# A change to a kernel

A Trainium2 kernel in raw Bass. Each change is traced through the code before it is run; then its result is given, and at the end why.

## The inputs

From the reference program:

~~~python
D_MODEL = 2048
BATCH = 1
SEQ = 256
DEPTH = 1
CHUNK = 64
Q_BLOCK = 128
D_MIX = D_MODEL
HGRN_WIDTH = D_MIX // 2
HGRN_DK = 128
HGRN_HEADS = HGRN_WIDTH // HGRN_DK
HGRN_DV = HGRN_WIDTH // HGRN_HEADS
FOX_WIDTH = D_MIX - HGRN_WIDTH
FOX_HEAD_DIM = 128
FOX_HEADS = FOX_WIDTH // FOX_HEAD_DIM
D_FF = ((8 * D_MODEL // 3 + 255) // 256) * 256
CONV_WIDTH = 3
EPS = 1e-6
FOX_GATE_BIAS_OFFSET = 2.0
IN_SIZES = (HGRN_HEADS * HGRN_DK, HGRN_HEADS * HGRN_DK, HGRN_WIDTH, HGRN_WIDTH,
            FOX_WIDTH, FOX_WIDTH, FOX_WIDTH, FOX_HEADS)
D_IN = sum(IN_SIZES)
DEPTH_2 = 2
N_MEM = 256
N_A_LAYERS = DEPTH_2 // 2
N_B_LAYERS = DEPTH_2 - N_A_LAYERS
HEAD_DIM = 128
MIX_WIDTH = D_MODEL
MEM_HEADS = 4
MEM_WIDTH = MEM_HEADS * HEAD_DIM
BRANCH_WIDTH = MIX_WIDTH - MEM_WIDTH
POOL_WINDOWS = (2, 4, 8, 16)
N_POOL_GROUPS = len(POOL_WINDOWS)
POOL_GROUP = BRANCH_WIDTH // N_POOL_GROUPS
MOBA_HEADS = BRANCH_WIDTH // HEAD_DIM
MOBA_BLOCK = 256
MOBA_TOPK = 3
Q_CHUNK = 64
def setup_inputs(seed=0):
    out = dict(first_inputs(seed))
    for name, value in second_inputs(seed + 1).items():
        if name != "x":
            out[name + "_2"] = value
    return out
def setup_inputs(seed=0):
    import zlib
    import numpy as np
    out = dict(_drawn_inputs(seed))
    spreads = {}
    factors = {'norm1_gain': 2.711,
     'hgrn_norm_gain': 6.517,
     'fox_gate_bias': 3.856,
     'norm2_gain': 4.063,
     'ffn_conv_b': 6.037,
     'final_norm_gain': 2.738,
     'mem_2': 3.74,
     'w_mem_kv_2': 3.602,
     'pool_scale_2': 8.0}
    for name, (base, spread) in spreads.items():
        noise = np.random.default_rng([zlib.crc32(name.encode()), seed]).standard_normal(out[name].shape)
        drawn = base * np.exp(spread * noise) if base else spread * noise
        out[name] = __import__('jax').numpy.asarray(drawn.astype(out[name].dtype))
    for name, factor in factors.items():
        out[name] = (out[name] * factor).astype(out[name].dtype)
    return out
~~~

## The kernel

This version passes the check below. Parts that the changes do not touch are left out, as marked.

~~~python
import concourse.bass as bass
from concourse import mybir
from contextlib import ExitStack
F32 = mybir.dt.float32
F32R = mybir.dt.float32r
U32 = mybir.dt.uint32
ALU = mybir.AluOpType
ACT = mybir.ActivationFunctionType
AX = mybir.AxisListType
P = 128
TOK = 256
TT = TOK // P
D = 2048
KT = D // P
HG = 1024
HH = HG // P
CHUNK = 64
NCH = TOK // CHUNK
DFF = 5632
FB = DFF // P
HB = FB // 2
BR = 1536
BB = BR // P
MH = 4
# ... lines 25 to 30 left out
SCALE = float(P) ** -0.5
NEG = -1e30
SLOT = 2048
RAWS = 4
RINGS = 3
# ... lines 36 to 39 left out
        self.source, self.mats, self.form, self.rhs = source, mats, form, rhs
        self.tile0, self.chunk0 = first
        self.end = (self.tile0 + chunks * tpc, self.chunk0 + chunks)
def program(nc, A):
    ctx = ExitStack()
    with ctx:
        def sb(name, shape, dt=F32):
            return ctx.enter_context(nc.sbuf_tensor(name, shape, dt))
        def sem(name):
            return ctx.enter_context(nc.semaphore(name))
        ident = sb("ident", [P, P])
        meanw = sb("meanw", [P, P])
# ... lines 52 to 54 left out
        scanmask = sb("scanmask", [P, TOK])
        colv = sb("colv", [P, 321])
        convp = sb("convp", [P, FB, 4])
        epsr = sb("epsr", [P, 1])
        epsl = sb("epsl", [P, 1])
        one1 = sb("one1", [P, 1])
        invcnt = sb("invcnt", [P, PAD])
        lb = sb("lb", [P, HH])
        omlb = sb("omlb", [P, HH])
        lbt = sb("lbt", [P, 4, HH])
        decay = sb("decay", [P, HH, NCH])
# ... lines 66 to 69 left out
        fbias = sb("fbias", [P, 1])
        fwraw = sb("fwraw", [P, KT, HH])
        base = (nc.sbuf_base + 31) // 32 * 32
        ctx.enter_context(nc.sbuf_tensor("fence", [P, 200 * 256], F32))
        K = 1024
        def at(name, kib, shape, dt=F32):
            return nc.alloc_sbuf_tensor_at(name, shape, dt, offset=base + int(kib * K))
        raw = at("raw", 0, [P, RAWS, SLOT])
        hl_ring = at("hl_ring", 32, [P, RINGS, 2, SLOT], F32R)
        hi, lo = hl_ring[:, :, 0, :], hl_ring[:, :, 1, :]
        xres = at("xres", 96, [P, KT, TOK])
        ahl = at("ahl", 112, [P, KT, 2, TOK], F32R)
        ah, al = ahl[:, :, 0, :], ahl[:, :, 1, :]
        scr = at("scr", 112, [P, 4, SLOT])
        arena = at("arena", 144, [P, 7, SLOT])
        memtok = at("memtok", 112, [P, TT, D])
        xtok = at("xtok", 128, [P, TT, D])
# ... lines 87 to 92 stand in the diff
        fwlo = at("fwlo", 184, [P, KT, P], F32R)
        ringscr = at("ringscr", 80, [P, 2 * SLOT])
        hhl = at("hhl", 144, [P, HB, 2, TOK], F32R)
        hh, hl = hhl[:, :, 0, :], hhl[:, :, 1, :]
# ... lines 97 to 100 left out
        phl = at("pooledhl", 176, [P, BB, 2, TOK], F32R)
# ... lines 102 to 105 left out
        ablk = flat.rearrange("p (b t) -> p b t", t=TOK)
        sflat = scr[:, :, :].rearrange("p s n -> p (s n)")
        sblk = sflat.rearrange("p (b t) -> p b t", t=TOK)
        rflat = arena[:, :, :]
        G = ctx.enter_context(nc.psum_tensor("G", [P, 4, 512], F32))
        SB = ctx.enter_context(nc.psum_tensor("SB", [P, 2, 512], F32))
        TB = ctx.enter_context(nc.psum_tensor("TB", [P, 512], F32))
        OB = ctx.enter_context(nc.psum_tensor("OB", [P, 512], F32))
        XP = [SB[:, 0, :], SB[:, 1, :], TB[:, :], OB[:, :]]
        memkv = nc.dram_tensor("memkv_scratch", (2, P, SLOT), F32, kind="Internal").ap()
        raw_loaded = [sem(f"raw_loaded{s}") for s in range(RAWS)]
        hi_ready, lo_ready, tile_used = sem("hi_ready"), sem("lo_ready"), sem("tile_used")
# ... lines 118 to 121 left out
        mem_loaded = [sem(f"mem_loaded{q}") for q in range(4)]
        vec_t, vec_ready = sem("vec_t"), sem("vec_ready")
        in_t, mem_hi, mem_lo, x_ready = sem("in_t"), sem("mem_hi"), sem("mem_lo"), sem("x_ready")
        lb_chain = sem("lb_chain")
        lb_exp = sem("lb_exp")
        stored, reloaded, out_stored = sem("stored"), sem("reloaded"), sem("out_stored")
        n_mean, n_xc, n_sq, n_stat = sem("n_mean"), sem("n_xc"), sem("n_sq"), sem("n_stat")
        n_ln, n_rstd, n_y, n_b, n_hi, n_lo = (sem("n_ln"), sem("n_rstd"), sem("n_y"), sem("n_b"),
# ... lines 130 to 136 stand in the diff
        r_sq, r_stat, r_ln, r_rstd, r_seq, r_hi, r_lo = (sem("r_sq"), sem("r_stat"), sem("r_ln"), sem("r_rstd"),
                                                  sem("r_seq"), sem("r_hi"), sem("r_lo"))
        conv_c, conv_1, conv_2, conv_s, h_hi, h_lo = (
            sem("conv_c"), sem("conv_1"), sem("conv_2"), sem("conv_s"), sem("h_hi"), sem("h_lo"))
        s_sc, s_mx, s_exp, s_inv, s_p, s_t, s_tc, s_o, s_tmp, s_hi, s_lo = (
            sem("s_scores"), sem("s_max"), sem("s_exp"), sem("s_inv"), sem("s_probs"), sem("s_probsT"),
            sem("s_probsT_sb"), sem("s_out"), sem("s_out_sb"), sem("s_out_hi"), sem("s_out_lo"))
        silu_done, p_seq, p_hi, p_lo = sem("silu_done"), sem("p_seq"), sem("p_hi"), sem("p_lo")
        pm_h, pm_l = sem("pm_hi"), sem("pm_lo")
        o_t, o_sb = sem("o_t"), sem("o_sb")
        q_scaled = sem("q_scaled")
        a_val, a_hi, a_lo = sem("a_value"), sem("a_hi"), sem("a_lo")
        n_sumx, n_sums = sem("n_sumx"), sem("n_sums")
        b_val, b_hi, b_lo = sem("b_value"), sem("b_hi"), sem("b_lo")
        half_added, gate_sum, up_sum, up_mul, pool_sum = (sem("half_added"), sem("gate_sum"), sem("up_sum"),
# ... lines 152 to 161 stand in the diff
            def source(c, t):
                n0 = half * HB * P + (c // 2) * 256
                return (vu if c % 2 else vg)[:, t * 8:t * 8 + 8, n0:n0 + 256]
# ... lines 165 to 170 left out
                return v[:, k:k + HB // 2, n0:n0 + P]
            return source
# ... lines 173 to 180 stand in the diff
        def full_source(w, col):
            v = kview(w)
            def source(c, t):
                return v[:, 4 * t:4 * t + 4, col + c * 512:col + (c + 1) * 512]
# ... lines 185 to 190 left out
        phases, tiles = {}, []
        at_ = [(0, 0)]
        def add(name, chunks, source, rhs, form="A", tpc=2, size=SLOT, mats=std_mats):
# ... lines 194 to 208 stand in the diff
        add("in0_branch", 6, std(A["w_in_2"][0], 0), act_ops)
        add("in0_gate", 6, std(A["w_in_2"][0], BR), act_ops)
        add("in0", 4, std(A["w_in_2"][0], 2 * BR), act_ops)
        add("pool", 6, pool_source, pool_ops, size=PG * P, mats=pool_mats)
# ... lines 213 to 243 left out
        def cut_phase(eng, act, name, evict, between=None):
            p = phases[name]
            for c in range(p.chunks):
                for t in range(p.tpc):
                    m = c * p.tpc + t
                    split(eng, act, p.tile0 + m + 2)
                    if between is not None:
                        between(m)
                evict(c)
        def no_evict(c):
            pass
        def pe_phase(eng, name, between=None, norm=None, halves=None):
            p = phases[name]
            xhl = p.rhs
            for c in range(p.chunks):
                pair = (p.chunk0 + c) % 2
                for t in range(p.tpc):
                    m = c * p.tpc + t
                    n = p.tile0 + m
                    s = n % RINGS
                    eng.wait_ge(lo_ready, n + 1)
                    if norm is not None and c == 0:
                        eng.wait_ge(n_lo, 4 * norm + 2 + 2 * t)
                    if halves is not None and c == 0:
                        for ready, count in halves[t]:
                            eng.wait_ge(ready, count)
                    if t == 0 and p.chunk0 + c >= 2:
                        eng.wait_ge(pair_free[pair], (p.chunk0 + c) // 2)
                    if name.startswith("down") and c == 0 and t < 2:
                        eng.wait_ge(h_lo, HB // 2 * int(name[-1]) + (6 if t == 0 else 11))
                    last = None
                    for b, ks, width, col, first, final in p.mats(c, t):
                        bank = 2 * pair + b
                        for q, (kt, k) in enumerate(ks):
# ... lines 278 to 296 stand in the diff
        def fold(eng, dst, pair):
            g = G[:, 2 * pair:2 * pair + 2, :].rearrange("p b (h t) -> p b t h", h=2)
            return eng.tensor_reduce(dst, g, AX.X, ALU.add)
        def pair_of(p, c):
            return (p.chunk0 + c) % 2
        def chunk_wait(eng, p, c):
            eng.wait_ge(tile_used, p.tile0 + (c + 1) * p.tpc)
        def left(ins, p, c):
            ins.then_inc(pair_free[pair_of(p, c)], 1)
        def left_wait(eng, p, c):
            eng.wait_ge(pair_free[pair_of(p, c)], (p.chunk0 + c) // 2 + 1)
        def copy_evict(eng, name, block0):
            p = phases[name]
            def evict(c):
                chunk_wait(eng, p, c)
                left(fold(eng, ablk[:, block0 + 2 * c:block0 + 2 * c + 2, :], pair_of(p, c)), p, c)
            return evict
# ... lines 314 to 322 left out
        def full_evict(eng, name, dst):
            p = phases[name]
            def evict(c):
                chunk_wait(eng, p, c)
                g = 2 * pair_of(p, c)
                left(eng.activation(dst[:, :, c * 512:(c + 1) * 512], G[:, g:g + 2, :], ACT.Copy), p, c)
            return evict
        def residual_evict(eng, name, alpha=None, norm=None):
            p = phases[name]
            def evict(c):
# ... lines 333 to 343 left out
                if c % 2 and norm is not None:
                    q = c // 2
                    left_wait(eng, p, c - 1)
                    left_wait(eng, p, c)
                    if norm >= 3:
                        sum_quarter(eng, quarter(xres, q), q, n_sumx)
                    else:
                        eng.wait_ge(n_sq, q + (4 * norm + 1))
                        sum_quarter(eng, quarter(SQUARES[norm], q), q, n_sums)
            return evict
        def phase_over(eng, name):
# ... lines 355 to 362 stand in the diff
        def quarter(t, q):
            return t[:, 4 * q:4 * q + 4, :]
        def pe_norm(eng, u):
            if u >= 3:
                for q in range(4):
                    eng.wait_ge(n_sumx, 4 * (u - 3) + q + 1)
                    last = eng.matmul(OB[:, 0:TOK], meanw[:, :], part[:, q, :], start=q == 0, stop=q == 3)
                last.then_inc(n_mean, 1)
# ... lines 371 to 399 left out
        def act_norm_out(eng, u, split=True, quarters=(0, 4)):
# ... lines 401 to 415 left out
        def dve_norm(eng, u, split=True, quarters=(0, 5)):
# ... lines 417 to 434 left out
        class Heads:
            def __init__(self, first, n, q, k, v, causal, out0, probs, gate=None, forget=False, cut=0):
# ... lines 437 to 442 left out
                    probs, probst = probs[:, 0:1024], probs[:, 1024:2048]
                self.p = [probs[:, 0:512].rearrange("p (a b) -> p a b", a=2),
# ... lines 445 to 451 stand in the diff
                if h < H.n:
                    g = H.first + h
# ... lines 454 to 490 left out
        def act_heads(eng, H, first=0, end=None):
            for step in range(first, H.n + 2 if end is None else end):
                h = step
                if h < H.n:
                    g = H.first + h
                    eng.wait_ge(s_mx, g + 1)
                    if h >= 2:
                        eng.wait_ge(s_t, g - 1)
                    for qt in range(TT):
                        nk = P * (qt + 1) if H.causal else TOK
                        ins = eng.activation(H.p[h % 2][:, qt, 0:nk], SB[:, g % 2, qt * TOK:qt * TOK + nk], ACT.Exp,
                                             bias=nmax[:, g % 2, qt:qt + 1], accum_out=psumr[:, g % 2, qt:qt + 1])
                    ins.then_inc(s_exp, 1)
                h = step - 1
                if 0 <= h < H.n:
                    g = H.first + h
                    eng.wait_ge(s_t, g + 1)
                    if h >= 2:
                        eng.wait_ge(s_o, g - 1)
                    n = 384 if H.causal else 512
                    eng.activation(H.t[h % 2][:, 0:n], TB[:, 0:n], ACT.Copy).then_inc(s_tc, 1)
                h = step - 2
                if 0 <= h < H.n:
                    g = H.first + h
                    if H.out0 is None:
                        continue
                    eng.wait_ge(s_tmp, g + 1)
                    eng.activation(ah[:, H.out0 + h, :], rstd[:, :], ACT.Copy).then_inc(s_hi, 1)
        def dve_heads(eng, H, first=0, end=None):
# ... lines 520 to 565 left out
        slot_tok = lambda s, n: rflat[:, s, :].rearrange("p (a n) -> p a n", a=2)
        fox = Heads(0, HH, lambda h: ablk[:, 32 + h, :], lambda h: ablk[:, 40 + h, :], tok_v(slot_tok(6, HG)),
                    True, None, ringscr[:, 0:SLOT], forget=True)
# ... lines 569 to 577 left out
        moba = Heads(12, BB, lambda h: ablk[:, 24 + h, :], lambda h: ablk[:, h, :], tok_v(vshared),
                     True, None, flat[:, 48 * TOK:48 * TOK + SLOT])
        W = PAD + TOK
        pads = [flat[:, 24 * TOK + b * PG * W:24 * TOK + (b + 1) * PG * W].rearrange("p (a t) -> p a t", a=PG)
# ... lines 582 to 596 stand in the diff
            for q in range(4):
                for j in range(TT):
                    sp.dma_start(memtok[:, j, q * 512:(q + 1) * 512],
                                 A["mem"][j * P:(j + 1) * P, q * 512:(q + 1) * 512]).then_inc(mem_loaded[q], 16)
# ... lines 601 to 616 left out
            def link(ins):
                count[0] += 1
                ins.then_inc(pool_seq, 1)
                pool.wait_ge(pool_seq, count[0])
# ... lines 621 to 657 left out
        def _(pe):
# ... lines 659 to 690 left out
            for v, n in enumerate((124, 105, 88)):
                last = pe.transpose(XP[0][:, v * P:v * P + n], vrows[0:n, v, :], ident[0:n, 0:n])
            last.then_inc(vec_t, 1)
            pe.wait_ge(x_ready, 8)
            pe_phase(pe, "mem_v0")
# ... lines 696 to 717 stand in the diff
                        last = pe.transpose(bank[:, 256 + t * P:256 + (t + 1) * P], head(KE, h)[:, c], ident[:, :])
                    last.then_inc(r_a, 1)
                h = step - 1
                if 0 <= h < HH:
                    pe.wait_ge(r_kt, h + 1)
                    if h >= 1:
# ... lines 724 to 730 stand in the diff
                if 0 <= h < HH:
                    pe.wait_ge(r_state, 3 * (h + 1))
                    pe.wait_ge(r_attn, h + 2)
# ... lines 734 to 757 stand in the diff
                pe_phase(pe, f"down{half}")
            pe_norm(pe, 2)
            for n in ("in0_branch", "in0_gate", "in0"):
                pe_phase(pe, n, norm=2)
# ... lines 762 to 791 left out
        def _(act):
# ... lines 793 to 813 left out
            act.activation(lbt[:, 2:4, :], lbt[:, 0:2, :], ACT.Exp).then_inc(lb_exp, 1)
# ... lines 815 to 817 left out
            cut_phase(act, True, "mem_k1", no_evict)
            act_norm_out(act, 0, quarters=(1, 3))
            cut_phase(act, True, "mem_v1", no_evict)
            act_norm_out(act, 0, quarters=(3, 4))
# ... lines 822 to 881 stand in the diff
            act_norm_out(act, 1)
            def ffn_evict(name):
                b0 = int(name[-1]) * (HB // 2)
                def evict(c):
                    i, n = c // 2, c // 2 + b0
                    if c % 2 == 0:
                        act.wait_ge(gate_sum, n + 1)
                        for b in range(2):
                            f = 2 * n + b
                            act.activation(cbuf[:, b, :], gsum[:, b, :], ACT.Identity, scale=convp[:, f, 2:3],
                                           bias=convp[:, f, 3:4]).then_inc(conv_c, 1)
# ... lines 893 to 953 left out
        def _(dve):
            counts = {}
            def link(sm, ins):
                key = sm.name
                counts[key] = counts.get(key, 0) + 1
                ins.then_inc(sm, 1)
                dve.wait_ge(sm, counts[key])
# ... lines 961 to 999 left out
            dve_norm(dve, 0, quarters=(1, 3))
            cut_phase(dve, False, "mem_v1", kv_evict("mem_v1", True))
# ... lines 1002 to 1053 stand in the diff
                    if h >= 2:
# ... lines 1055 to 1086 stand in the diff
                p = phases[name]
                b0 = int(name[-1]) * (HB // 2)
                def evict(c):
# ... lines 1090 to 1225 left out
~~~

## The check

Each version is built for the chip and then run in the instruction-level simulator with its race detector on. The run must end, and the outputs must be finite and agree with the reference within bounds. A version can fail by a data race, a semaphore race, a deadlock, NaN or inf, wrong values, a read of memory that it has not written, or a refusal by the build. The simulator fills memory that was never written with NaN and refuses most reads of bytes that still belong to an earlier tile.

## Change 1, to the kernel above

~~~diff
--- before.py
+++ after.py
@@ -87,6 +87,10 @@
         memhl = at("memhl", 144, [P, KT, 2, TOK], F32R)
         memh, meml = memhl[:, :, 0, :], memhl[:, :, 1, :]
         normt = at("normt", 176, [P, KT, TOK])
+        normx = at("normx", 80, [P, KT, TOK])
+        fox_hi = at("fox_hi", 160, [P, HH, TOK], F32R)
+        fox_lo = at("fox_lo", 176, [P, HH, TOK], F32R)
+        fox_span = at("fox_span", 160, [P, 3, HH, TOK], F32R)
         vrows = at("vrows", 184, [P, 3, P])
         stage = at("stage", 192, [P, SLOT])
         fwhi = at("fwhi", 176, [P, KT, P], F32R)
@@ -130,7 +134,7 @@
                                               sem("n_hi"), sem("n_lo"))
         fw_loaded, fb_loaded, fw_hi, fw_lo = sem("fw_loaded"), sem("fb_loaded"), sem("fw_hi"), sem("fw_lo")
         fg_done, fg_seq, fg_act, fw_zero = sem("fg_done"), sem("fg_seq"), sem("fg_act"), sem("fw_zero")
-        f_hi, f_lo = sem("f_hi"), sem("f_lo")
+        f_hi, f_lo, g_silu = sem("f_hi"), sem("f_lo"), sem("g_silu")
         g_sig, g_seq, g_ln, g_act = sem("g_sig"), sem("g_seq"), sem("g_ln"), sem("g_act")
         r_a, r_kt, r_attn, r_kv, r_state, r_o, r_oev = (sem("r_a"), sem("r_kt"), sem("r_attn"),
                                                        sem("r_kv"), sem("r_state"), sem("r_o"), sem("r_oev"))
@@ -152,10 +156,10 @@
                                                           sem("up_mul"), sem("pool_sum"))
         def kview(w):
             return w.rearrange("(t p) n -> p t n", p=P)
-        def std(w, col):
+        def std(w, col, halves=(0, 1)):
             v = kview(w)
             def source(c, t):
-                return v[:, t * 8:t * 8 + 8, col + c * 256:col + (c + 1) * 256]
+                return v[:, halves[t] * 8:halves[t] * 8 + 8, col + c * 256:col + (c + 1) * 256]
             return source
         def ffn_source(half):
             vg, vu = kview(A["w_ffn_gate"]), kview(A["w_ffn_up"])
@@ -173,8 +177,10 @@
         def pool_source(c, t):
             b = 2 * c + t
             return A["pool_w"][b // PG].rearrange("(t p) n -> p t n", p=P)[:, :, (b % PG) * P:(b % PG + 1) * P]
-        def std_mats(c, t):
-            return [(b, [(k, t * 8 + k) for k in range(8)], 256, b * P, t == 0, t == 1) for b in (0, 1)]
+        def std_mats(c, t, halves=(0, 1)):
+            return [(b, [(k, halves[t] * 8 + k) for k in range(8)], 256, b * P, t == 0, t == 1) for b in (0, 1)]
+        def turned_mats(c, t):
+            return std_mats(c, t, (1, 0))
         def down_mats(c, t):
             n = HB // 2
             return [(t // 2, [(k, (t % 2) * n + k) for k in range(n)], P, 0, t % 2 == 0, t % 2 == 1)]
@@ -194,15 +200,22 @@
             p = phases[name] = Phase(name, chunks, tpc, size, source, mats, form, rhs, at_[0])
             at_[0] = p.end
             tiles.extend((p, c, t) for c in range(chunks) for t in range(tpc))
-        mem_ops, act_ops, h_ops, pool_ops = memhl, ahl, hhl, phl
+        def pairs(hl):
+            return lambda k: hl[:, k, :, :]
+        def mixed(k):
+            return ahl[:, k, :, :] if k < HH else fox_span[:, 0:3:2, k - HH, :]
+        mem_ops, act_ops, h_ops, pool_ops = pairs(memhl), pairs(ahl), pairs(hhl), pairs(phl)
         for l in range(2):
             add(f"mem_k{l}", 2, std(A["w_mem_kv"][l], 0), mem_ops)
             add(f"mem_v{l}", 2, std(A["w_mem_kv"][l], 512), mem_ops, form="B")
-        add("in_qf", 8, std(A["w_in"], 0), act_ops)
+        add("in_f", 4, std(A["w_in"], HG), act_ops)
+        add("in_q", 4, std(A["w_in"], 0), act_ops)
         add("in_i", 2, full_source(A["w_in"], 2 * HG), act_ops, form="F", tpc=4, mats=full_mats)
-        add("in_gqk", 12, std(A["w_in"], 3 * HG), act_ops)
+        add("in_fk", 4, std(A["w_in"], 5 * HG), act_ops)
+        add("in_fq", 4, std(A["w_in"], 4 * HG), act_ops)
         add("in_v", 2, full_source(A["w_in"], 6 * HG), act_ops, form="F", tpc=4, mats=full_mats)
-        add("out", 8, std(A["w_out"], 0), act_ops)
+        add("in_g", 4, std(A["w_in"], 3 * HG), act_ops)
+        add("out", 8, std(A["w_out"], 0, (1, 0)), mixed, mats=turned_mats)
         for half in range(2):
             add(f"ffn{half}", HB, ffn_source(half), act_ops)
             add(f"down{half}", 8, down_source(half), h_ops, tpc=4, size=HB // 2 * P, mats=down_mats)
@@ -278,19 +291,19 @@
                             st, sp = first and q == 0, final and q == len(ks) - 1
                             if p.form == "A":
                                 w = slice(kt * width + col, kt * width + col + P)
-                                eng.matmul(G[:, bank, :], hi[:, s, w], xhl[:, k, :, :], start=st, stop=False)
-                                last = eng.matmul(G[:, bank, 0:TOK], lo[:, s, w], xhl[:, k, 0, :], start=False, stop=sp)
+                                eng.matmul(G[:, bank, :], hi[:, s, w], xhl(k), start=st, stop=False)
+                                last = eng.matmul(G[:, bank, 0:TOK], lo[:, s, w], xhl(k)[:, 0, :], start=False, stop=sp)
                             elif p.form == "F":
                                 w = slice(kt * width, (kt + 1) * width)
                                 tok = slice(b * P, (b + 1) * P)
-                                eng.matmul(G[:, bank, :], xhl[:, k, 0, tok], hi[:, s, w], start=st, stop=False)
-                                eng.matmul(G[:, bank, :], xhl[:, k, 0, tok], lo[:, s, w], start=False, stop=False)
-                                last = eng.matmul(G[:, bank, :], xhl[:, k, 1, tok], hi[:, s, w], start=False, stop=sp)
+                                eng.matmul(G[:, bank, :], xhl(k)[:, 0, tok], hi[:, s, w], start=st, stop=False)
+                                eng.matmul(G[:, bank, :], xhl(k)[:, 0, tok], lo[:, s, w], start=False, stop=False)
+                                last = eng.matmul(G[:, bank, :], xhl(k)[:, 1, tok], hi[:, s, w], start=False, stop=sp)
                             else:
                                 w = slice(kt * width, (kt + 1) * width)
                                 tok = slice(b * P, (b + 1) * P)
-                                eng.matmul(G[:, bank, :], xhl[:, k, 0, tok], hl_ring[:, s, :, w], start=st, stop=False)
-                                last = eng.matmul(G[:, bank, 0:TOK], xhl[:, k, 1, tok], hi[:, s, w], start=False, stop=sp)
+                                eng.matmul(G[:, bank, :], xhl(k)[:, 0, tok], hl_ring[:, s, :, w], start=st, stop=False)
+                                last = eng.matmul(G[:, bank, 0:TOK], xhl(k)[:, 1, tok], hi[:, s, w], start=False, stop=sp)
                     last.then_inc(tile_used, 1)
                     if between is not None:
                         between(m)
@@ -355,8 +368,8 @@
             p = phases[name]
             left_wait(eng, p, p.chunks - 2)
             left_wait(eng, p, p.chunks - 1)
-        NORMS = {0: (0, None, normt), 1: (16, None, normt), 2: (32, None, xres), 3: (48, 80, xres), 4: (64, 96, xres)}
-        SQUARES = {0: normt, 1: normt, 2: sblk, 3: normt, 4: normt}
+        NORMS = {0: (0, None, normt), 1: (16, None, normx), 2: (32, None, xres), 3: (48, 80, xres), 4: (64, 96, xres)}
+        SQUARES = {0: normt, 1: normx, 2: sblk, 3: normt, 4: normt}
         part = ablk[:, 52:56, :]
         def sum_quarter(eng, src, q, sm):
             eng.tensor_reduce(part[:, q, :], src.rearrange("p k t -> p t k"), AX.X, ALU.add).then_inc(sm, 1)
@@ -445,7 +458,8 @@
                           probs[:, 512:1024].rearrange("p (a b) -> p a b", a=2)]
                 self.t = [probst[:, 0:512], probst[:, 512:1024]]
         rblk = ringscr[:, :].rearrange("p (b t) -> p b t", t=TOK)
-        fcT, fcN, fx, fe, ones = (rblk[:, 8 + b, :] for b in range(5))
+        fcT, fcN = (rblk[:, 8 + b, :] for b in range(2))
+        fx, fe, ones, fabs = (ablk[:, 24 + b, :] for b in range(4))
         def pe_heads(eng, H, first=0, end=None):
             for step in range(first, H.n + 2 if end is None else end):
                 h = step
@@ -582,15 +596,14 @@
                 for b in range(2)]
         def pool_out(g):
             return pads[g % 2][:, :, PAD:W]
-        T = [scr[:, s, :] for s in range(4)]
+        T0, KD, B = ringscr[:, 0:SLOT], ringscr[:, SLOT:2 * SLOT], rflat[:, 6, :]
         V_TOK = slot_tok(2, HG)
         def head(t, h):
             return t[:, h * TOK:(h + 1) * TOK]
-        attn_sb = [T[0][:, 256 * b:256 * b + 256] for b in range(2)]
-        kend_sb = [T[0][:, 512 + 384 * b:896 + 384 * b] for b in range(2)]
-        state = [T[0][:, 1280 + 384 * b:1664 + 384 * b].rearrange("p (a b) -> p a b", a=3) for b in range(2)]
+        attn_sb = [T0[:, 256 * b:256 * b + 256] for b in range(2)]
+        kend_sb = [T0[:, 512 + 384 * b:896 + 384 * b] for b in range(2)]
+        state = [T0[:, 1280 + 384 * b:1664 + 384 * b].rearrange("p (a b) -> p a b", a=3) for b in range(2)]
         QD, KE, GS, OUT = rflat[:, 0, :], rflat[:, 1, :], rflat[:, 3, :], rflat[:, 0, :]
-        KD = T[3]
         block = ctx.enter_context(nc.Block())
         @block.sync
         def _(sp):
@@ -696,22 +709,21 @@
             pe_norm(pe, 0)
             for n in ("mem_k1", "mem_v1"):
                 pe_phase(pe, n)
-            pe_phase(pe, "in_qf", norm=0)
+            pe_phase(pe, "in_f", norm=0)
+            pe_phase(pe, "in_q")
             pe.wait_ge(fw_lo, 1)
             for k in range(KT):
                 for r, (l_, r_) in enumerate(((fwhi[:, k, :], ah[:, k, :]), (fwhi[:, k, :], al[:, k, :]),
                                               (fwlo[:, k, :], ah[:, k, :]))):
                     last = pe.matmul(TB[:, 0:TOK], l_, r_, start=k == 0 and r == 0, stop=k == KT - 1 and r == 2)
             last.then_inc(fg_done, 1)
-            for n in ("in_i", "in_gqk", "in_v"):
-                pe_phase(pe, n)
-            phase_over(pe, "in_v")
+            pe_phase(pe, "in_i")
             def recur(step):
                 h = step
                 if h < HH:
                     if h >= 2:
                         pe.wait_ge(r_attn, h)
-                    bank = G[:, h % 2, :]
+                    bank = SB[:, h % 2, :]
                     for t in range(TT):
                         c = slice(t * P, (t + 1) * P)
                         pe.matmul(bank[:, t * P:(t + 1) * P], head(KD, h)[:, c], head(QD, h)[:, c], start=True, stop=True)
@@ -724,7 +736,7 @@
                         pe.wait_ge(r_state, 3 * h)
                     for n in range(NCH - 1):
                         c = (0, 2, 1)[n] * P
-                        last = pe.matmul(G[:, 2, n * P:(n + 1) * P], kend_sb[h % 2][:, c:c + P],
+                        last = pe.matmul(TB[:, n * P:(n + 1) * P], kend_sb[h % 2][:, c:c + P],
                                          V_TOK[:, n // 2, h * P:(h + 1) * P], start=True, stop=True)
                     last.then_inc(r_kv, 1)
                 h = step - 2
@@ -734,24 +746,45 @@
                     if h >= 1:
                         pe.wait_ge(r_oev, h)
                     for t in range(TT):
-                        pe.matmul(G[:, 3, t * P:(t + 1) * P], V_TOK[:, t, h * P:(h + 1) * P],
+                        pe.matmul(OB[:, t * P:(t + 1) * P], V_TOK[:, t, h * P:(h + 1) * P],
                                   attn_sb[h % 2][:, t * P:(t + 1) * P], start=True, stop=False)
                         for n in range(max(1, 2 * t), 2 * t + 2):
                             c = slice(n * CHUNK, (n + 1) * CHUNK)
-                            last = pe.matmul(G[:, 3, c], state[h % 2][:, n - 1, :], head(QD, h)[:, c],
+                            last = pe.matmul(OB[:, c], state[h % 2][:, n - 1, :], head(QD, h)[:, c],
                                              start=False, stop=n % 2 == 1)
                     last.then_inc(r_o, 1)
-            pe.wait_ge(fg_seq, 7)
-            pe_heads(pe, fox, 0, 4)
-            pe.wait_ge(r_attn, 1)
-            for step in range(HH + 2):
-                pe_heads(pe, fox, 4 + step, min(5 + step, HH + 2))
-                recur(step)
-            for b in range(4):
-                pe.wait_ge(r_sq, 2 * (b + 1))
-                pe.matmul(G[:, b, :], meanw[:, :], rflat[:, 1, b * 512:(b + 1) * 512], start=True, stop=True)\
-                    .then_inc(r_stat, 1)
-            pe_phase(pe, "out", halves=(((r_lo, 4),), ((f_lo, 1),)))
+            def beside_fk(m):
+                if m == 0:
+                    pe.wait_ge(r_attn, 1)
+                    pe.wait_ge(fg_seq, 1)
+                    left_wait(pe, phases["in_i"], 1)
+                recur(m)
+            def beside_fq(m):
+                if m < 2:
+                    recur(8 + m)
+                if m == 3:
+                    pe.wait_ge(r_oev, HH)
+                    for b in range(4):
+                        pe.wait_ge(r_sq, 2 * (b + 1))
+                        pe.matmul(XP[b], meanw[:, :], KE[:, b * 512:(b + 1) * 512], start=True, stop=True)\
+                            .then_inc(r_stat, 1)
+            def beside_v(m):
+                if m == 4:
+                    pe.wait_ge(r_ln, 4)
+                    pe.wait_ge(fg_seq, 7)
+                    left_wait(pe, phases["in_v"], 0)
+                if m >= 4:
+                    pe_heads(pe, fox, m - 4, m - 3)
+            def beside_g(m):
+                if m == 0:
+                    left_wait(pe, phases["in_v"], 1)
+                if m < 6:
+                    pe_heads(pe, fox, 4 + m, 5 + m)
+            pe_phase(pe, "in_fk", between=beside_fk)
+            pe_phase(pe, "in_fq", between=beside_fq)
+            pe_phase(pe, "in_v", between=beside_v)
+            pe_phase(pe, "in_g", between=beside_g)
+            pe_phase(pe, "out", halves=(((f_lo, 2),), ((r_lo, 4),)))
             pe_norm(pe, 1)
             for half in range(2):
                 pe_phase(pe, f"ffn{half}", norm=1)
@@ -822,60 +855,92 @@
             act.wait_ge(fw_loaded, 16)
             act.wait_ge(fw_zero, 2)
             act.activation(fwhi[:, :, 0:HH], fwraw[:, :, :], ACT.Copy).then_inc(fw_hi, 1)
-            cut_phase(act, True, "in_qf", no_evict)
-            phase_over(act, "in_qf")
-            act.activation(rflat[:, 1, :], rflat[:, 1, :], ACT.Sigmoid).then_inc(g_sig, 1)
-            cut_phase(act, True, "in_i", full_evict(act, "in_i", V_TOK))
-            cut_phase(act, True, "in_gqk", no_evict)
-            phase_over(act, "in_gqk")
-            act.activation(GS, GS, ACT.Silu).then_inc(g_act, 1)
-            act.wait_ge(stored, 32)
-            cut_phase(act, True, "in_v", full_evict(act, "in_v", slot_tok(6, HG)))
-            phase_over(act, "in_v")
-            act.wait_ge(fg_seq, 2)
-            act.activation(fe, fcT, ACT.Exp, scale=-1.0).then_inc(fg_act, 1)
-            act.wait_ge(fg_act, 1)
-            act.activation(fe, fe, ACT.Ln, bias=one1[:, 0:1]).then_inc(fg_act, 1)
-            act.wait_ge(g_seq, 1)
-            act.activation(T[0], rflat[:, 1, :], ACT.Ln).then_inc(g_act, 1)
-            act_heads(act, fox, 0, 1)
-            act.wait_ge(g_seq, 10)
-            act.activation(T[0], T[2], ACT.Exp).then_inc(g_act, 1)
-            act_heads(act, fox, 1, 2)
-            act.wait_ge(g_seq, 12)
-            act.activation(T[0], T[2], ACT.Exp, scale=-1.0).then_inc(g_act, 1)
-            act_heads(act, fox, 2, 3)
-            act.wait_ge(g_seq, 14)
-            act.activation(T[0], T[0], ACT.Exp).then_inc(g_act, 1)
-            act_heads(act, fox, 3, 4)
-            for step in range(HH + 2):
-                act_heads(act, fox, 4 + step, min(5 + step, HH + 2))
+            cut_phase(act, True, "in_f", no_evict)
+            def beside_q(m):
+                if m == 0:
+                    phase_over(act, "in_f")
+                    act.activation(rflat[:, 1, :], rflat[:, 1, :], ACT.Sigmoid).then_inc(g_sig, 1)
+                if m == 2:
+                    act.wait_ge(g_seq, 1)
+                    act.activation(T0, rflat[:, 1, :], ACT.Ln).then_inc(g_act, 1)
+                if m == 5:
+                    act.wait_ge(g_seq, 10)
+                    act.activation(T0, B, ACT.Exp).then_inc(g_act, 1)
+            i_values = full_evict(act, "in_i", V_TOK)
+            def beside_i(m):
+                if m == 1:
+                    act.wait_ge(g_seq, 12)
+                    act.activation(T0, B, ACT.Exp, scale=-1.0).then_inc(g_act, 1)
+                if m == 3:
+                    act.wait_ge(g_seq, 14)
+                    act.activation(T0, T0, ACT.Exp).then_inc(g_act, 1)
+            def recur(step):
                 h = step
                 if h < HH:
                     act.wait_ge(r_a, h + 1)
                     if h >= 2:
                         act.wait_ge(r_kv, h - 1)
-                    act.activation(kend_sb[h % 2][0:CHUNK, 0:256], G[0:CHUNK, h % 2, 256:512], ACT.Copy)
-                    act.activation(kend_sb[h % 2][CHUNK:P, 256:384], G[CHUNK:P, h % 2, 256:384], ACT.Copy)\
+                    act.activation(kend_sb[h % 2][0:CHUNK, 0:256], SB[0:CHUNK, h % 2, 256:512], ACT.Copy)
+                    act.activation(kend_sb[h % 2][CHUNK:P, 256:384], SB[CHUNK:P, h % 2, 256:384], ACT.Copy)\
                         .then_inc(r_kt, 1)
                 h = step - 2
                 if 0 <= h < HH:
                     act.wait_ge(r_o, h + 1)
-                    act.activation(head(OUT, h), G[:, 3, 0:256], ACT.Copy).then_inc(r_oev, 1)
+                    act.activation(head(OUT, h), OB[:, 0:256], ACT.Copy).then_inc(r_oev, 1)
                     act.wait_ge(r_oev, h + 1)
                     act.activation(head(KE, h), head(OUT, h), ACT.Square).then_inc(r_sq, 1)
-            act.wait_ge(s_tmp, HH)
-            act.activation(ah[:, HH:KT, :], ablk[:, 32:40, :], ACT.Copy).then_inc(f_hi, 1)
+            def beside_fk(m):
+                if m == 0:
+                    act.wait_ge(r_attn, 1)
+                recur(m)
+            def beside_fq(m):
+                if m < 2:
+                    recur(8 + m)
+                if m == 4:
+                    for b in range(4):
+                        act.wait_ge(r_stat, b + 1)
+                        act.activation(KE[:, b * 512:(b + 1) * 512], XP[b], ACT.Ln, bias=epsr[:, 0:1],
+                                       scale=float(D // P)).then_inc(r_ln, 1)
+                if m == 5:
+                    for b in range(4):
+                        act.wait_ge(r_ln, b + 1)
+                        quarter = KE[:, b * 512:(b + 1) * 512]
+                        act.activation(quarter, quarter, ACT.Exp, scale=-0.5).then_inc(r_rstd, 1)
+            def beside_v(m):
+                if m == 1:
+                    act.wait_ge(fg_seq, 2)
+                    act.activation(fe, fabs, ACT.Exp, scale=-1.0).then_inc(fg_act, 1)
+                    act.wait_ge(fg_act, 1)
+                    act.activation(fe, fe, ACT.Ln, bias=one1[:, 0:1]).then_inc(fg_act, 1)
+                if m >= 4:
+                    act_heads(act, fox, m - 4, m - 3)
+            def silu_g(c):
+                left_wait(act, phases["in_g"], c)
+                act.activation(GS[:, c * 512:(c + 1) * 512], GS[:, c * 512:(c + 1) * 512], ACT.Silu).then_inc(g_silu, 1)
+            def beside_g(m):
+                if m < 6:
+                    act_heads(act, fox, 4 + m, 5 + m)
+                if m == 3:
+                    act.wait_ge(s_tmp, 4)
+                    act.activation(fox_hi[:, 0:4, :], ablk[:, 32:36, :], ACT.Copy).then_inc(f_hi, 1)
+                if m == 4:
+                    silu_g(0)
+                    silu_g(1)
+                if m == 6:
+                    silu_g(2)
+                    act.wait_ge(s_tmp, HH)
+                    act.activation(fox_hi[:, 4:8, :], ablk[:, 36:40, :], ACT.Copy).then_inc(f_hi, 1)
+            cut_phase(act, True, "in_q", no_evict, between=beside_q)
+            cut_phase(act, True, "in_i", i_values, between=beside_i)
+            cut_phase(act, True, "in_fk", no_evict, between=beside_fk)
+            cut_phase(act, True, "in_fq", no_evict, between=beside_fq)
+            cut_phase(act, True, "in_v", full_evict(act, "in_v", slot_tok(6, HG)), between=beside_v)
+            cut_phase(act, True, "in_g", no_evict, between=beside_g)
+            act.wait_ge(tile_used, phases["in_g"].end[0])
             for b in range(4):
-                act.wait_ge(r_stat, b + 1)
-                act.activation(KE[:, b * 512:(b + 1) * 512], G[:, b, :], ACT.Ln, bias=epsr[:, 0:1],
-                               scale=float(D // P)).then_inc(r_ln, 1)
-            for b in range(4):
-                act.wait_ge(r_ln, b + 1)
-                quarter = KE[:, b * 512:(b + 1) * 512]
-                act.activation(quarter, quarter, ACT.Exp, scale=-0.5).then_inc(r_rstd, 1)
-            for b in range(4):
-                act.wait_ge(r_seq, 2 * (b + 1))
+                if b == 2:
+                    silu_g(3)
+                act.wait_ge(r_seq, 5 + b)
                 act.activation(ah[:, 2 * b:2 * b + 2, :], ablk[:, 2 * b:2 * b + 2, :], ACT.Copy).then_inc(r_hi, 1)
             cut_phase(act, True, "out", squares_evict(act, "out", 1))
             act_norm_scale(act, 1)
@@ -1002,52 +1067,48 @@
             dve_norm(dve, 0, quarters=(3, 5))
             dve.wait_ge(fw_hi, 1)
             dve.tensor_tensor(fwlo[:, :, 0:HH], fwraw[:, :, :], fwhi[:, :, 0:HH].bitcast(F32), ALU.subtract).then_inc(fw_lo, 1)
-            cut_phase(dve, False, "in_qf", copy_evict(dve, "in_qf", 0))
-            cut_phase(dve, False, "in_i", no_evict)
-            dve.wait_ge(g_sig, 1)
-            for h in range(HH):
-                f = head(rflat[:, 1, :], h)
-                ins = dve.tensor_scalar(f, f, omlb[:, h:h + 1], lb[:, h:h + 1], ALU.mult, ALU.add)
-            link(g_seq, ins)
-            cut_phase(dve, False, "in_gqk", copy_evict(dve, "in_gqk", 24))
-            cut_phase(dve, False, "in_v", no_evict)
-            phase_over(dve, "in_v")
-            dve.wait_ge(fg_done, 1)
-            dve.wait_ge(fb_loaded, 16)
-            link(fg_seq, dve.tensor_scalar(fx, TB[:, 0:TOK], fbias[:, 0:1], None, ALU.add))
-            link(fg_seq, dve.scalar_tensor_tensor(fcT, fx, -1.0, fx, ALU.mult, ALU.max))
-            link(fg_seq, dve.memset(ones, 1.0))
-            dve.wait_ge(fg_act, 2)
-            link(fg_seq, dve.scalar_tensor_tensor(fx, fx, 0.0, fe, ALU.min, ALU.subtract))
-            link(fg_seq, dve.tensor_tensor_scan(fcT, ones, fx, 0.0, ALU.mult, ALU.add))
-            link(fg_seq, dve.tensor_scalar(fcN, fcT, -1.0, None, ALU.mult))
-            dve.tensor_scalar(rflat[:, 4, :], rflat[:, 4, :], SCALE, None, ALU.mult).then_inc(fg_seq, 1)
-            link(g_seq, dve.tensor_scalar(T[1], rflat[:, 1, :], -1.0, 1.0, ALU.mult, ALU.add))
-            dve_heads(dve, fox, 0, 1)
-            dve.wait_ge(g_act, 2)
-            for h in range(HH):
-                dve.tensor_tensor_scan(head(T[2], h), scanmask[:, :], head(T[0], h), 0.0,
-                                       ALU.mult, ALU.add).then_inc(g_seq, 1)
-            dve_heads(dve, fox, 1, 2)
-            dve.wait_ge(g_act, 3)
-            dve.tensor_copy(decay[:, :, :], T[0].rearrange("p (h n c) -> p h n c", h=HH, c=CHUNK)[:, :, :, CHUNK - 1])\
-                .then_inc(g_seq, 1)
-            dve.scalar_tensor_tensor(QD, QD, SCALE, T[0], ALU.mult, ALU.mult).then_inc(g_seq, 1)
-            dve_heads(dve, fox, 2, 3)
-            dve.wait_ge(g_act, 4)
-            dve.tensor_tensor(KD, T[1], T[0], ALU.mult).then_inc(g_seq, 1)
-            b4 = T[2].rearrange("p (n c) -> p n c", c=CHUNK)
-            dve.wait_ge(g_seq, 13)
-            dve.tensor_tensor(T[0].rearrange("p (n c) -> p n c", c=CHUNK),
-                              b4[:, :, CHUNK - 1:CHUNK].broadcast_to([P, HH * NCH, CHUNK]), b4, ALU.subtract).then_inc(g_seq, 1)
-            dve_heads(dve, fox, 3, 4)
-            dve.wait_ge(g_act, 5)
-            dve.tensor_tensor(KE, T[1], T[0], ALU.mult).then_inc(g_seq, 1)
-            dve.wait_ge(g_seq, 15)
-            dve.memset(T[0][:, 0:1280], 0.0).then_inc(r_attn, 1)
-            dve.wait_ge(r_attn, 1)
-            for step in range(HH + 2):
-                dve_heads(dve, fox, 4 + step, min(5 + step, HH + 2))
+            cut_phase(dve, False, "in_f", copy_evict(dve, "in_f", 8))
+            def beside_q(m):
+                if m == 0:
+                    dve.wait_ge(g_sig, 1)
+                    for h in range(HH):
+                        f = head(rflat[:, 1, :], h)
+                        ins = dve.tensor_scalar(f, f, omlb[:, h:h + 1], lb[:, h:h + 1], ALU.mult, ALU.add)
+                    ins.then_inc(g_seq, 1)
+                if m == 3:
+                    dve.wait_ge(g_act, 1)
+                    dve.tensor_scalar(rflat[:, 1, :], rflat[:, 1, :], -1.0, 1.0, ALU.mult, ALU.add).then_inc(g_seq, 1)
+                    dve.wait_ge(stored, 32)
+                if m in (3, 4):
+                    for h in range(4 * (m - 3), 4 * (m - 3) + 4):
+                        dve.tensor_tensor_scan(head(B, h), scanmask[:, :], head(T0, h), 0.0,
+                                               ALU.mult, ALU.add).then_inc(g_seq, 1)
+            def beside_i(m):
+                if m == 0:
+                    dve.wait_ge(fg_done, 1)
+                    dve.wait_ge(fb_loaded, 16)
+                    dve.tensor_scalar(fx, TB[:, 0:TOK], fbias[:, 0:1], None, ALU.add).then_inc(fg_seq, 1)
+                    dve.wait_ge(g_act, 2)
+                    phase_over(dve, "in_q")
+                    dve.tensor_copy(decay[:, :, :], T0.rearrange("p (h n c) -> p h n c", h=HH, c=CHUNK)[:, :, :, CHUNK - 1])\
+                        .then_inc(g_seq, 1)
+                    dve.scalar_tensor_tensor(QD, QD, SCALE, T0, ALU.mult, ALU.mult).then_inc(g_seq, 1)
+                if m == 2:
+                    dve.wait_ge(g_act, 3)
+                    dve.wait_ge(g_seq, 2)
+                    dve.tensor_tensor(KD, rflat[:, 1, :], T0, ALU.mult).then_inc(g_seq, 1)
+                    b4 = B.rearrange("p (n c) -> p n c", c=CHUNK)
+                    dve.wait_ge(g_seq, 13)
+                    dve.tensor_tensor(T0.rearrange("p (n c) -> p n c", c=CHUNK),
+                                      b4[:, :, CHUNK - 1:CHUNK].broadcast_to([P, HH * NCH, CHUNK]), b4,
+                                      ALU.subtract).then_inc(g_seq, 1)
+                if m == 4:
+                    dve.wait_ge(g_act, 4)
+                    dve.tensor_tensor(KE, rflat[:, 1, :], T0, ALU.mult).then_inc(g_seq, 1)
+                    dve.wait_ge(g_seq, 15)
+                    dve.memset(T0[:, 0:1280], 0.0).then_inc(r_attn, 1)
+                    dve.wait_ge(r_attn, 1)
+            def recur(step):
                 h = step
                 if h < HH:
                     dve.wait_ge(r_kt, h + 1)
@@ -1055,32 +1116,78 @@
                         dve.wait_ge(r_o, h - 1)
                     dve.copy_predicated(attn_sb[h % 2].rearrange("p (a b) -> p a b", a=2),
                                         chunktri[:, :].bitcast(U32).unsqueeze(1).broadcast_to([P, 2, P]),
-                                        G[:, h % 2, 0:256].rearrange("p (a b) -> p a b", a=2)).then_inc(r_attn, 1)
+                                        SB[:, h % 2, 0:256].rearrange("p (a b) -> p a b", a=2)).then_inc(r_attn, 1)
                 h = step - 1
                 if 0 <= h < HH:
                     dve.wait_ge(r_kv, h + 1)
                     if h >= 2:
                         dve.wait_ge(r_o, h - 1)
                     st = state[h % 2]
-                    dve.tensor_copy(st[:, 0, :], G[:, 2, 0:P]).then_inc(r_state, 1)
+                    dve.tensor_copy(st[:, 0, :], TB[:, 0:P]).then_inc(r_state, 1)
                     for n in (1, 2):
                         dve.wait_ge(r_state, 3 * h + n)
                         dve.scalar_tensor_tensor(st[:, n, :], st[:, n - 1, :], decay[:, h, n:n + 1],
-                                                 G[:, 2, n * P:(n + 1) * P], ALU.mult, ALU.add).then_inc(r_state, 1)
-            dve.wait_ge(f_hi, 1)
-            dve.tensor_tensor(al[:, HH:KT, :], ablk[:, 32:40, :], ah[:, HH:KT, :].bitcast(F32), ALU.subtract).then_inc(f_lo, 1)
-            for b in range(5):
-                if b < 4:
-                    c = slice(b * 512, (b + 1) * 512)
-                    dve.wait_ge(r_rstd, b + 1)
-                    link(r_seq, dve.scalar_tensor_tensor(OUT[:, c], OUT[:, c], colv[:, 228:229], KE[:, c],
-                                                         ALU.mult, ALU.mult))
-                    link(r_seq, dve.tensor_tensor(OUT[:, c], OUT[:, c], GS[:, c], ALU.mult))
-                if b:
-                    k = slice(2 * b - 2, 2 * b)
-                    dve.wait_ge(r_hi, b)
-                    dve.tensor_tensor(al[:, k, :], ablk[:, k, :], ah[:, k, :].bitcast(F32), ALU.subtract)\
-                        .then_inc(r_lo, 1)
+                                                 TB[:, n * P:(n + 1) * P], ALU.mult, ALU.add).then_inc(r_state, 1)
+            def beside_fq(m):
+                if m < 2:
+                    recur(8 + m)
+                if m == 6:
+                    for b in range(4):
+                        c = slice(b * 512, (b + 1) * 512)
+                        dve.wait_ge(r_rstd, b + 1)
+                        dve.scalar_tensor_tensor(OUT[:, c], OUT[:, c], colv[:, 228:229], KE[:, c],
+                                                 ALU.mult, ALU.mult).then_inc(r_seq, 1)
+            def beside_v(m):
+                if m == 0:
+                    dve.scalar_tensor_tensor(fabs, fx, -1.0, fx, ALU.mult, ALU.max).then_inc(fg_seq, 1)
+                    dve.memset(ones, 1.0).then_inc(fg_seq, 1)
+                if m == 2:
+                    dve.wait_ge(fg_act, 2)
+                    dve.scalar_tensor_tensor(fx, fx, 0.0, fe, ALU.min, ALU.subtract).then_inc(fg_seq, 1)
+                    dve.wait_ge(fg_seq, 4)
+                    dve.tensor_tensor_scan(fcT, ones, fx, 0.0, ALU.mult, ALU.add).then_inc(fg_seq, 1)
+                    dve.wait_ge(fg_seq, 5)
+                    dve.tensor_scalar(fcN, fcT, -1.0, None, ALU.mult).then_inc(fg_seq, 1)
+                if m == 3:
+                    phase_over(dve, "in_fq")
+                    dve.tensor_scalar(rflat[:, 4, :], rflat[:, 4, :], SCALE, None, ALU.mult).then_inc(fg_seq, 1)
+                if m >= 4:
+                    dve_heads(dve, fox, m - 4, m - 3)
+            def gated(b):
+                c = slice(b * 512, (b + 1) * 512)
+                dve.wait_ge(g_silu, b + 1)
+                dve.wait_ge(r_seq, 4)
+                dve.tensor_tensor(OUT[:, c], OUT[:, c], GS[:, c], ALU.mult).then_inc(r_seq, 1)
+            def lower(b):
+                k = slice(2 * b, 2 * b + 2)
+                dve.wait_ge(r_hi, b + 1)
+                dve.tensor_tensor(al[:, k, :], ablk[:, k, :], ah[:, k, :].bitcast(F32), ALU.subtract).then_inc(r_lo, 1)
+            def beside_g(m):
+                if m < 6:
+                    dve_heads(dve, fox, 4 + m, 5 + m)
+                if m == 4:
+                    dve.wait_ge(f_hi, 1)
+                    dve.tensor_tensor(fox_lo[:, 0:4, :], ablk[:, 32:36, :], fox_hi[:, 0:4, :].bitcast(F32),
+                                      ALU.subtract).then_inc(f_lo, 1)
+                if m == 6:
+                    gated(0)
+                    gated(1)
+                if m == 7:
+                    dve.wait_ge(f_hi, 2)
+                    dve.tensor_tensor(fox_lo[:, 4:8, :], ablk[:, 36:40, :], fox_hi[:, 4:8, :].bitcast(F32),
+                                      ALU.subtract).then_inc(f_lo, 1)
+                    gated(2)
+            cut_phase(dve, False, "in_q", copy_evict(dve, "in_q", 0), between=beside_q)
+            cut_phase(dve, False, "in_i", no_evict, between=beside_i)
+            cut_phase(dve, False, "in_fk", copy_evict(dve, "in_fk", 40), between=recur)
+            cut_phase(dve, False, "in_fq", copy_evict(dve, "in_fq", 32), between=beside_fq)
+            cut_phase(dve, False, "in_v", no_evict, between=beside_v)
+            cut_phase(dve, False, "in_g", copy_evict(dve, "in_g", 24), between=beside_g)
+            lower(0)
+            gated(3)
+            lower(1)
+            lower(2)
+            lower(3)
             cut_phase(dve, False, "out", residual_evict(dve, "out", norm=1))
             dve_norm(dve, 1)
             def ffn_evict(name):
~~~

### Trace

1. The hunks in order.
- Buffers: `normx` (80-96 KiB), `fox_hi` (160-168), `fox_lo` (176-184), `fox_span` (160-184).
- Semaphore `g_silu` added.
- `std` and `std_mats` take `halves`; `turned_mats` is new.
- `rhs` becomes a function; `mixed` reads `ahl` or `fox_span`. Phases split into in_f, in_q, in_i, in_fk, in_fq, in_v, in_g; out is turned.
- The matmuls in `pe_phase` call `xhl(k)`.
- Norm 1 moves from `normt` to `normx`.
- `fx, fe, ones` move to ablk 24-26, with the new `fabs` at ablk 27; `fcT, fcN` stay in ringscr.
- `T` is replaced by `T0`, `KD` (ringscr) and `B` (arena slot 6).
- PE: recurrence moves from G to SB/TB/OB, running beside weight tiles.
- ACT and DVE: the same interleaving, with new counts on g_act, r_seq, f_hi and f_lo.

2. Phases. The w_in columns are 0 q, HG f, 2HG i, 3HG g, 4HG fox q, 5HG fox k, 6HG v. The evict bases 8, 0, 40, 32 and 24 match the old layout (q 0, f 8, g 24, fox q 32, fox k 40). Chunks are 4+4+2+4+4+2+4 = 24, against 8+2+12+2 = 24, so pair parity for `out` is unchanged. For out, tile t=0 loads half 1 and its ks are 8..15; `first` is still t==0. Source and operand agree.

3. `mixed` for k=8: `fox_span[:, 0:3:2, 0, :]` is [P,2,256], from rows 0 (160 KiB = fox_hi) and 2 (176 KiB = fox_lo). The shape equals `ahl[:, k, :, :]`. Partitions come from dim 0 alone, as the Trainium skill's SBUF page requires. Row 1 (168-176, GS) is skipped.

4. Does the interleaving deadlock? With three ring slots, splitting tile n+2 needs tile n-1 used. PE runs tile n and then between(m), and tile n needs only the split from iteration m-1. ACT and DVE run split(n+2), between(m), evict. So between(m) on one engine may wait for between(m) on another, but must not need a tile beyond n+2. The waits are tested against this.

5. Gate chain. DVE in_q m=0 gives g_seq 1. ACT m=2 runs Ln into T0, g_act 1. DVE m=3: 1-f in place, g_seq 2, after g_act 1 shows that Ln has read f. Scans at m=3 and 4 bring 3..10. ACT m=5 waits 10, g_act 2. DVE in_i m=0: decay 11, QD 12. ACT m=1 waits 12, g_act 3. DVE m=2: KD 13, waits 13, difference into T0 14. ACT m=3 waits 14, g_act 4. DVE m=4: KE in place 15, waits 15, memset, r_attn 1. Each overwrite of T0 follows a wait on its last reader. Counts close.

6. B and the stage buffer share 192 KiB. `dve.wait_ge(stored, 32)` precedes the first scan. The store's issuing lines are left out; the printed wait orders the bytes. T0 at 80 KiB is written earlier, and no printed earlier user of ringscr exists.

7. fg: fwhi/fwlo (176-192) are read before fg_done. DVE waits fg_done in in_i m=0, and in_fk's evict (184-192) and in_fq's evict (176-184) come later. TB is read by fx (fg_seq 1), and PE waits `fg_seq, 1` before the recurrence writes TB. `fabs` reads fx in in_v m=0 with no direct DVE wait. The Trainium skill's VectorE page warns that queue order does not make same-engine read-after-write safe. Is it ordered? PE waited fg_seq 1 before recur(0), which raises r_a, ACT then raises r_kt, and DVE waits r_kt. Ordered.

8. Recurrence, step 0: PE writes SB[0], r_a 1; ACT copies out, r_kt 1; DVE copies, r_attn 2. Step 4: PE waits r_attn 4 (head 2 copied, bank SB[0] free), r_kt 4, r_state 9, then for head 2 r_state 9, r_attn 4, r_oev 2. All come from steps up to 3. ACT step 4 waits r_a 5, r_kv 3, r_o 3. DVE waits r_kt 5, r_o 3, r_kv 4. The last step, 9, is in in_fq m=1. No wait needs a later tile. ACT reads SB before DVE does, through r_kt, and PE returns after r_attn, so the bank-collision rule of the PSUM page is met. TB is held by r_state and OB by r_oev.

9. Statistics at in_fq m=3 write SB, TB and OB. Head 7's output matmul had waited r_attn 9 and r_state 24, and r_oev 8 is waited here. ACT m=4 reads them (r_ln), m=5 gives r_rstd 1..4, DVE m=6 gives r_seq 1..4. Squares overwrite KE head h only after its transpose, which precedes r_o. Closed.

10. fcT (88 KiB) lies over KD. DVE writes it in in_v m=2, after r_rstd 4, which follows every KD read. fg_seq: fabs 2, ones 3, fx 4, scan 5, fcN 6, q scale 7. ACT m=1 waits 2; DVE m=2 waits fg_act 2. `phase_over(dve, "in_fq")` covers q before scaling.

11. Fox heads: steps 0..3 in in_v m=4..7, steps 4..9 in in_g m=0..5, ten in all. PE waits r_ln 4, fg_seq 7 and in_v chunk 0, whose 512 columns hold heads 0-3. Step 3 reaches V of head 1. Chunk 1 is waited at in_g m=0, before step 4. Slot 6 held B, last read before g_act 3 and g_seq 14. The printed exp code puts probs in T0's bytes; recurrence readers there ended before r_ln. Inner lines of `pe_heads` and `dve_heads` are left out; whether they read `ones` or `fx` is not visible.

12. in_g evict chunk 0 writes ablk 24-25 and chunk 1 writes 26-27. fx and ones were last read by the scan (fg_seq 5 waited), fe by fg_seq 4, fabs by ACT before fg_act 2. Closed for printed readers.

13. fox_hi covers V_TOK, whose reads ended with r_o. ACT m=3 waits s_tmp 4, f_hi 1; DVE m=4 subtracts ablk 32:36 into fox_lo[0:4], the same bytes element by element. ACT m=6 waits s_tmp 8, f_hi 2; DVE m=7 finishes, f_lo 2. PE's out t=0 waits `f_lo, 2`. The fox q bytes of those heads were consumed before their outputs landed.

14. Gating tail. silu 0,1 at ACT m=4 need chunks evicted after DVE m=1 and m=3. silu 2 at m=6 needs the evict after m=5. DVE: gated 0,1 at m=6, gated 2 at m=7, then lower(0), gated(3), lower(1..3). ACT: r_seq 5, 6, then silu_g(3), r_seq 7, 8. lower(0) needs r_hi 1, given after r_seq 5; gated(3) needs g_silu 4, given before ACT waits 7. No cycle. ACT writes `ah` only after `tile_used` reaches in_g's end, so PE has finished with ahl. PE t=1 waits r_lo 4.

15. Norm 1. normt would overlap fox_lo while out reads it; normx at 80-96 instead overlies probs, fcT and fcN. Their last readers precede s_tmp 8, which ACT waited. `part` (196-200) lies over v, also finished. Some of FFN's buffers are not printed, but the folds follow tile_used of ffn tiles, themselves behind n_lo.

16. Weighing: every printed count and overlap closes. The riskiest new access is in_g's evict over `fx, fe, ones, fabs`, closed by `dve.wait_ge(fg_seq, 5)` for printed readers; next is fcT over KD, closed by the r_rstd waits. What remains is in unseen lines, mainly a race if a hidden reader exists. The forecast is a pass.

Verdict before the run: it passes the check (chance of passing: 82 in 100).

### Result

The version read memory that it had not written, or went out of bounds.

~~~text
RuntimeError: Attempt to read data for sbuf tensor fox_span_62 (id: 42) accessed memory that's potentially conflicting with
  - fox_hi_60 (line 76, 
~~~

## Trying a fix

The message names fox_span as the tensor being read and fox_hi as the conflicting owner. Only `mixed` reads `fox_span`, and nothing writes through it. ACT's Copies write `fox_hi` (160-168 KiB), and DVE's subtractions write `fox_lo` (176-184 KiB), as separate allocations. The change thus sets off the refusal when `out` reads its first tile, whose operands are k = 8..15. Step 3 checked shape and addresses, but not ownership; fox_lo has the same slip. For one operand to read both halves, the repair must write and read one allocation. Views of `fox_span` would do that, but would keep the arena's GS inside it. `fox_hl` at 152-168 KiB instead uses KE and V_TOK: KE's last reads give r_seq 1..4 before the Fox heads, and V_TOK's last reads give r_o. `normx` is written and read under its own name in the printed tables.

~~~diff
--- before.py
+++ after.py
@@ -89,7 +89,6 @@
         normt = at("normt", 176, [P, KT, TOK])
         normx = at("normx", 80, [P, KT, TOK])
-        fox_hi = at("fox_hi", 160, [P, HH, TOK], F32R)
-        fox_lo = at("fox_lo", 176, [P, HH, TOK], F32R)
-        fox_span = at("fox_span", 160, [P, 3, HH, TOK], F32R)
+        fox_hl = at("fox_hl", 152, [P, HH, 2, TOK], F32R)
+        fox_hi, fox_lo = fox_hl[:, :, 0, :], fox_hl[:, :, 1, :]
         vrows = at("vrows", 184, [P, 3, P])
         stage = at("stage", 192, [P, SLOT])
@@ -204,5 +203,5 @@
             return lambda k: hl[:, k, :, :]
         def mixed(k):
-            return ahl[:, k, :, :] if k < HH else fox_span[:, 0:3:2, k - HH, :]
+            return ahl[:, k, :, :] if k < HH else fox_hl[:, k - HH, :, :]
         mem_ops, act_ops, h_ops, pool_ops = pairs(memhl), pairs(ahl), pairs(hhl), pairs(phl)
         for l in range(2):
~~~

Writes and matmul reads now share `fox_hl`, laid out like `ahl`: 8 heads of 2 KiB fill 152-168 KiB. OUT ends at 152 and GS starts at 168, so neither is touched. No count changes. ACT's first write waits s_tmp 4, which DVE gives after its KE reads, and V_TOK's readers ended earlier. The remaining risk is a left-out user of KE's bytes, or a second fault in `out` or norm 1 that this refusal hid. A pass is likely. Chance of passing: 84 in 100.

The patched version passed the check.

The run confirms that operands written and read through `fox_hl` pass, and that the check finds no second fault behind the refusal; the patched version was not run on a chip. The patch only quiets the ownership check: the same values reach the same matmuls in the same order. It gives up the old place at 176-184 KiB and now relies on KE's slot being free. That DVE raises `s_tmp` rests on left-out lines, so that part of the forecast was a guess.

## Why change 1 failed

The deciding rule comes from the message and the stated check: bytes written through one allocation belong to it, even where another allocation has equal addresses. Before the change, `out` read k = 8 to 15 from `ahl`, through which both halves had been written. Nothing printed suggests that the chip would read other bytes: an operand is one start address with steps and counts (the Trainium skill, SBUF), and PE waits `f_lo` 2.

The trace in hindsight. Step 3 went wrong. It equated "row 0 (160 KiB = fox_hi)" and "row 2 (176 KiB = fox_lo)" with the tensors that hold the values, and closed on address, shape and partition step. Step 13 checked the waits `f_hi` and `f_lo` on the same footing: they order the accesses but do not change the owner. Step 16 then called every overlap closed. Step 4 has a separate slip that did not cause the failure: as iteration m splits tile n+2, tile n needs the split from iteration m-2, not m-1.

The printed code showed the difference. The passing operands `ahl`, `memhl` and `hhl` are each one `at(...)` call, with the high and low halves sliced from it. The patched version gives the Fox operands the same form. The chain of counts in step 5 and the tail in step 14 agree with the printed lines on a recount.

To carry over. When a change adds an allocation that spans others so that one operand can read them together, check that the writes go through that same allocation or views of it. Matching addresses and correct semaphores do not satisfy this checker.
